# A change to a kernel

A Trainium2 kernel in Tile for eight cores. Each change is traced through the code before it is run; then its result is given, and at the end why.

## The inputs

From the reference program:

~~~python
D_MODEL = 1024
BATCH = 1
SEQ = 128
DEPTH = 1
DEC_BATCH = 1
DEC_SEQ = 1024
PAST_LEN = 128
GRID_W = 64
N_HEADS = 16
HEAD_DIM = 64
D_RWKV = N_HEADS * HEAD_DIM
D_CONV = D_MODEL
CONV_W = 3
D_DECAY_LORA = 64
D_AAA_LORA = 64
D_GATE_LORA = 128
D_FF = 4 * D_MODEL
N_BRANCH = 2
D_IN_PROJ = 3 * D_RWKV + 2 * D_DECAY_LORA + 2 * D_AAA_LORA + D_GATE_LORA + 3 * D_CONV + N_BRANCH * D_MODEL
EPS = 1e-6
LNX_EPS = 64e-5
kernel_name = 'bidir_rwkv7_shortconv_flow_step'
_drawn_inputs = setup_float32
def setup_float32(seed: int = 0) -> dict:
    key = jax.random.key(0)
    ks = jax.random.split(key, 32)
    def nrm(i, shape, scale):
        return scale * jax.random.normal(ks[i], shape, dtype=jnp.float32)
    st_shape = (DEC_BATCH, DEPTH, N_HEADS, HEAD_DIM, HEAD_DIM)
    return {
        'x_prompt': nrm(0, (BATCH, SEQ, D_MODEL), 1.0),
        'x_sample': nrm(1, (DEC_BATCH, DEC_SEQ, D_MODEL), 1.0),
        'state_rwkv_fwd': nrm(2, st_shape, 0.5),
        'state_rwkv_bwd': nrm(3, st_shape, 0.5),
        'c': nrm(4, (DEC_BATCH, D_MODEL), 1.0),
        'c_ctx': nrm(5, (D_MODEL,), 1.0),
        'norm1_g': 1.0 + nrm(6, (DEPTH, D_MODEL), 0.05),
        'norm2_g': 1.0 + nrm(7, (DEPTH, D_MODEL), 0.05),
        'w_ada': nrm(8, (DEPTH, D_MODEL, 6 * D_MODEL), 0.5 * D_MODEL ** -0.5),
        'b_ada': nrm(9, (DEPTH, 6 * D_MODEL), 0.02),
        'w_in': nrm(10, (DEPTH, D_MODEL, D_IN_PROJ), D_MODEL ** -0.5),
        'w0': -1.0 + nrm(11, (DEPTH, 2, D_RWKV), 0.3),
        'w2': nrm(12, (DEPTH, 2, D_DECAY_LORA, D_RWKV), 0.1),
        'a0': nrm(13, (DEPTH, 2, D_RWKV), 0.1),
        'a2': nrm(14, (DEPTH, 2, D_AAA_LORA, D_RWKV), 0.5 * D_AAA_LORA ** -0.5),
        'g2': nrm(15, (DEPTH, D_GATE_LORA, D_RWKV), D_GATE_LORA ** -0.5),
        'k_k': 0.85 + nrm(16, (DEPTH, D_RWKV), 0.05),
        'k_a': 1.0 + nrm(17, (DEPTH, D_RWKV), 0.05),
        'r_k': nrm(18, (DEPTH, N_HEADS, HEAD_DIM), 0.1),
        'lnx_w': 1.0 + nrm(19, (DEPTH, D_RWKV), 0.05),
        'lnx_b': nrm(20, (DEPTH, D_RWKV), 0.02),
        'conv_w': nrm(21, (DEPTH, CONV_W, D_CONV), CONV_W ** -0.5),
        'w_pa': nrm(22, (DEPTH, D_RWKV, D_MODEL), D_RWKV ** -0.5),
        'w_pb': nrm(23, (DEPTH, D_CONV, D_MODEL), D_CONV ** -0.5),
        'w_o': nrm(24, (DEPTH, D_MODEL, D_MODEL), D_MODEL ** -0.5),
        'w_ff1': nrm(25, (DEPTH, D_MODEL, D_FF), D_MODEL ** -0.5),
        'w_ff2': nrm(26, (DEPTH, D_FF, D_MODEL), D_FF ** -0.5),
        'final_norm_g': 1.0 + nrm(27, (D_MODEL,), 0.05),
    }
def setup_float32(seed=0):
    import zlib
    import numpy as np
    out = dict(_drawn_inputs(seed))
    spreads = {}
    factors = {'state_rwkv_fwd': 8.0,
     'state_rwkv_bwd': 8.0,
     'k_k': 22.925,
     'lnx_w': 8.0,
     'lnx_b': 42.744,
     'norm2_g': 3.048}
    for name, (base, spread) in spreads.items():
        noise = np.random.default_rng([zlib.crc32(name.encode()), seed]).standard_normal(out[name].shape)
        drawn = base * np.exp(spread * noise) if base else spread * noise
        out[name] = __import__('jax').numpy.asarray(drawn.astype(out[name].dtype))
    for name, factor in factors.items():
        out[name] = (out[name] * factor).astype(out[name].dtype)
    return out
def setup_inputs():
    return {k: jnp.asarray(v).astype(jnp.bfloat16) for k, v in setup_float32(0).items()}
~~~

## The kernel

This version passes the check below. Parts that the changes do not touch are left out, as marked.

~~~python
import math
from contextlib import ExitStack
import ml_dtypes
import numpy as np
from concourse import bass, mybir
from concourse.kernels.custom_comms.mesh import (
    tile_mesh_allgather_device,
    tile_mesh_alltoall_device,
)
BF = mybir.dt.bfloat16
F32 = mybir.dt.float32
AF = mybir.ActivationFunctionType
ALU = mybir.AluOpType
GROUPS = [list(range(8))]
AXES = ("core_a", "core_b", "hbm")
C0 = 0.5 * math.exp(-0.5)
LEVELS = (2, 4, 8, 16, 32)
def input_shard_spec():
    return {
        "x_prompt": (None, AXES, None),
        "x_sample": (None, AXES, None),
        "state_rwkv_fwd": (None, None, AXES, None, None),
# ... lines 23 to 37 left out
def _constants():
    i = np.arange(64)
    row, col = np.meshgrid(i, i, indexing="ij")
    parts, where, at = [], {}, 0
    def put(name, a):
        nonlocal at
        if a.shape[0] == 64:
            a = np.concatenate([a, a], 0)
        parts.append(a.astype(np.float32))
        where[name] = (at, a.shape[1])
        at += a.shape[1]
    put("ident", np.eye(128))
    put("eye2", np.eye(64))
    blk = np.kron(np.eye(2), np.ones((64, 64)))
    put("blk", blk)
    put("proj", np.eye(128) - blk / 64.0)
    put("ones", np.ones((128, 128)))
    for d in range(2):
        lt = (row < col) if d == 0 else (row > col)
        le = (row <= col) if d == 0 else (row >= col)
        put(f"amask{d}", np.concatenate([-1.0 * lt, 1.0 * le, -1.0 * lt, 1.0 * le], 1))
        own = (row == col + 1) & (col % 2 == 0) if d == 0 else (col == row + 1) & (row % 2 == 0)
        put(f"l0t{d}", own.T)
        for m in LEVELS:
            keep = np.array([c for c in range(64) if (c // m) % 2 == d])
            pair = (i[:, None] // (2 * m) == keep[None, :] // (2 * m)) & ((i[:, None] // m) % 2 == 1 - d)
            put(f"pm{d}_{m}", pair)
    return np.concatenate(parts, 1).astype(ml_dtypes.bfloat16), where
def kernel(tc, ins, outs):
# ... lines 67 to 69 left out
    with es:
        main = es.enter_context(tc.sbuf_pool(name="main", bufs=1))
        class Region:
            def __init__(self, lo, hi):
                self.at, self.hi = lo, hi
            def tile(self, shape, dt, name):
                n = int(np.prod(shape[1:])) * (4 if dt == F32 else 2)
                n = (n + 31) // 32 * 32
                t = main.tile(shape, dt, name=name, tag=name, offset=self.at)
                self.at += n
                assert self.at <= self.hi, (name, self.at, self.hi)
                return t
        A0, B0, C0_, P0, END = 0, 65536, 65536 + 49152, 65536 + 49152 + 65536, 212800
        sb = Region(P0, END)
# ... lines 84 to 88 left out
        def zps(shape, dt=F32):
            return pz.tile(shape, dt, tag="z", name="zps")
        def wps(shape, dt=F32):
            return pw.tile(shape, dt, tag="w", name="wps")
        def cps(shape, dt=F32):
            return pc.tile(shape, dt, tag="c", name="cps")
        pid = sync.partition_id()
        cnp, cw = _constants()
        cdram = nc.inline_tensor(cnp, name="consts")
        cst = sb.tile([128, cnp.shape[1]], BF, name="cst")
        def K(name):
            a, n = cw[name]
            return cst[:, a : a + n]
        vrow = [sb.tile([n, 128], BF, name=f"vrow{i}") for i, n in enumerate((22, 36))]
        vec = sb.tile([128, 72], F32, name="vec")
        eps6 = sb.tile([128, 1], F32, name="eps6")
        epsl = sb.tile([128, 1], F32, name="epsl")
        xT = sb.tile([128, 8, 144], BF, name="xT")
        modall = sb.tile([128, 48, 2], F32, name="modall")
        fng = sb.tile([128, 8], F32, name="fng")
        wada = se.tile([128, 8, 768], BF, name="wada")
        xs = se.tile([128, 1024], BF, name="xs")
        xp = se.tile([16, 1024], BF, name="xp")
        junk2 = se.tile([16, 1024], BF, name="junk2")
        wlo = se.tile([128, 8, 384], BF, name="wlo")
        xall = sx.tile([128, 8, 8, 144], BF, name="xall")
        xhT = se.tile([128, 8, 144], BF, name="xhT")
        xno = se.tile([128, 8, 144], BF, name="xno")
        wz = [(sx if g < 7 else sb).tile([128, 8, 128], BF, name=f"wz{g}") for g in range(8)]
        ET_ = mybir.EngineType
        start = ExitStack()
        start.enter_context(tc.manual_schedule(engines={ET_.SP, ET_.PE, ET_.DVE, ET_.Activation}))
        zero = se.tile([128, 512], BF, name="zero")
        dve.memset(zero[:], 0.0)
        for _ in range(10):
            pwarm = zps([128, 512])
            pe.matmul(pwarm[:], lhsT=zero[:, 0:128], rhs=zero[:], start=True, stop=True)
        ss = sb.tile([128, 2], F32, name="ss")
        dve.memset(ss[:], 1.0)
        dve.memset(eps6[:], 1e-6)
        dve.memset(epsl[:], 64e-5)
        ln_exp = "natural_log_exp_and_others"
        first = act.preload_act_table_set(ln_exp)
        sync.dma_start(out=cst[:, 0:128], in_=cdram[:, 0:128])
        sync.dma_start(out=xs[:], in_=ins["x_sample"][0])
        act.dma_start(out=xp[:], in_=ins["x_prompt"][0])
        w_in3 = ins["w_in"][0].rearrange("(a p) m -> p a m", p=128)
        rows = {}
        at = [0, 0]
        def vload(eng, half, name, ap, n):
            eng.dma_start(out=vrow[half][at[half] : at[half] + n, :], in_=ap)
            rows[name] = 32 * half + at[half]
            at[half] += n
        def by128(ap):
            return ap.rearrange("(a b) -> a b", b=128)
        w2s = sb.tile([128, 128], BF, name="w2s")
        a2s = sb.tile([128, 128], BF, name="a2s")
        g2s = sb.tile([128, 128], BF, name="g2s")
        stl = sb.tile([128, 2, 64], BF, name="stl")
# ... lines 148 to 165 left out
        def V(name, i=0, n=1):
            return vec[:, rows[name] + i : rows[name] + i + n]
        ident = K("ident")
        def vec_in(half):
            n = (22, 36)[half]
            pv = zps([128, 64], BF)
            pe.transpose(pv[:, 0:n], vrow[half][:, :], ident[0:n, 0:n])
            dve.tensor_copy(vec[:, 32 * half : 32 * half + n], pv[:, 0:n])
        vec_in(0)
        cth = sb.tile([128, 16], F32, name="cth")
# ... lines 176 to 180 left out
        sc = sb.tile([128, 8, 2], BF, name="sc")
# ... lines 182 to 187 left out
        junk = se.tile([128, 1024], BF, name="junk")
        act.activation(junk[:], xs[:], AF.Square, accum_out=ss[:, 0:1])
        dve.scalar_tensor_tensor(out=junk2[:], in0=xp[:], scalar=1.0, in1=xp[:], op0=ALU.mult, op1=ALU.mult, accum_out=ss[0:16, 1:2])
        rs = sb.tile([128, 2], F32, name="rs")
        act.activation(rs[:], ss[:], AF.Ln, bias=eps6[:], scale=1.0 / 1024)
        act.activation(rs[:], rs[:], AF.Exp, scale=-0.5)
        act.preload_act_table_set("exp_and_others")
        xsn = se.tile([128, 1024], BF, name="xsn")
        xpn = se.tile([16, 1024], BF, name="xpn")
        dve.tensor_scalar(out=xsn[:], in0=xs[:], scalar1=rs[:, 0:1], scalar2=None, op0=ALU.mult)
        dve.tensor_scalar(out=xpn[:], in0=xp[:], scalar1=rs[0:16, 1:2], scalar2=None, op0=ALU.mult)
        def xpose(dst, a, b):
            for k0 in (0, 4):
                pt = wps([128, 4, 256], BF)
                for k in range(4):
                    kt = k0 + k
                    pe.transpose(pt[:, k, 0:128], a[:, kt * 128 : kt * 128 + 128], ident)
                    pe.transpose(pt[:, k, 128:144], b[:, kt * 128 : kt * 128 + 128], ident[0:16, 0:16])
                if k0:
                    act.activation(dst[:, k0 : k0 + 4, :], pt[:, :, 0:144], AF.Copy)
                else:
                    dve.tensor_copy(dst[:, k0 : k0 + 4, :], pt[:, :, 0:144])
        xpose(xhT, xsn, xpn)
        pm = zps([128, 6, 2])
        for t in range(6):
            for kt in range(8):
                pe.matmul(pm[:, t, :], lhsT=wada[:, kt, t * 128 : t * 128 + 128], rhs=sc[:, kt, :], start=kt == 0, stop=kt == 7)
        mown = sb.tile([128, 6, 2], F32, name="mown")
        dve.tensor_tensor(out=mown[:], in0=pm[:], in1=V("b_ada", 0, 6).unsqueeze(2).to_broadcast([128, 6, 2]), op=ALU.add)
        with tc.collective(replica_groups=GROUPS, shared_outs=[xall[:], modall[:]], sems=5) as cc:
            sems = cc.sems
            def send(i):
                return cc.remote_dma_broadcast_einops(
                    xall[:, :, 2 * i : 2 * i + 2, :], xhT[:, 2 * i : 2 * i + 2, :], remote_sem=sems[i], repeat="R p k t -> S p R k t"
                )
            i0 = send(0)
            im = cc.remote_dma_broadcast_einops(
                modall[:].rearrange("p (r t) c -> p r (t c)", r=8), mown[:].rearrange("p t c -> p (t c)"), remote_sem=sems[4], repeat="R p f -> S p R f"
            )
            inc = [i0] + [send(i) for i in (1, 2, 3)]
# ... lines 228 to 230 left out
        zbase = [0, 1024, 2048, 4480, 5504, 3456, 6528, 7552]
        def wzload(g):
            sync.dma_start(out=wz[g][:], in_=w_in3[:, :, bass.ds(pid * 128 + zbase[g], 128)])
        vec_in(1)
        xpose(xT, xs, xp)
        dve.tensor_copy(wz[1][:, 0, 0:2], modall[:, 0, :])
        wzload(1)
        sync.dma_start(out=w2s[:], in_=ins["w2"][0].rearrange("d l m -> (d l) m"))
        sync.dma_start(out=a2s[:], in_=ins["a2"][0].rearrange("d l m -> (d l) m"))
        wzload(0)
        sync.dma_start(out=cst[:, 128:], in_=cdram[:, 128:])
        wzload(2)
        sync.dma_start(out=g2s[:], in_=ins["g2"][0])
        sync.dma_start(out=stl[:, 0, :], in_=ins["state_rwkv_fwd"][0, 0].rearrange("h v k -> (h v) k"))
        sync.dma_start(out=stl[:, 1, :], in_=ins["state_rwkv_bwd"][0, 0].rearrange("h v k -> (h v) k"))
        start.close()
        order_sp = ExitStack()
        order_sp.enter_context(tc.manual_schedule(engines={ET_.SP}))
        sh1, sc1, gt1, sh2, sc2, gt2 = [modall[:, 8 * j : 8 * j + 8, :] for j in range(6)]
        m1 = sb.tile([128, 8, 2], F32, name="m1")
        m2 = sb.tile([128, 8, 2], F32, name="m2")
        g1h = sb.tile([128, 8, 2], F32, name="g1h")
        dve.scalar_tensor_tensor(out=m1[:], in0=sc1, scalar=1.0, in1=V("g1", 0, 8).unsqueeze(2).to_broadcast([128, 8, 2]), op0=ALU.add, op1=ALU.mult)
        tok = [slice(0, 128), slice(128, 144)]
        def modulate(eng, out, in_, kt, s):
            if eng is act:
                act.activation(out, in_, AF.Identity, scale=m1[:, kt, s : s + 1], bias=sh1[:, kt, s : s + 1])
            else:
                eng.tensor_scalar(out=out, in0=in_, scalar1=m1[:, kt, s : s + 1], scalar2=sh1[:, kt, s : s + 1], op0=ALU.mult, op1=ALU.add)
        def mod_all(kts, r0, r1, engs):
            for kt, eng in zip(kts, engs):
                v = xall[:, r0:r1, kt, tok[0]]
                modulate(eng, v, v, kt, 0)
        def mod_prompt(kts, engs):
            for kt, eng in zip(kts, engs):
                v = xall[:, :, kt, tok[1]]
                modulate(eng, v, v, kt, 1)
        for kt in range(8):
# ... lines 269 to 272 left out
        lo = sb.tile([128, 3, 144], BF, name="lo")
        lo_at = sb.at
        loall = sb.tile([128, 8, 3, 144], BF, name="loall")
        def low_rank():
            pl = wps([128, 2, 144])
            pl1 = wps([128, 144])
            for j, o in ((0, pl[:, 0, :]), (1, pl1[:]), (2, pl[:, 1, :])):
                for kt in range(8):
                    pe.matmul(o, lhsT=wlo[:, kt, j * 128 : j * 128 + 128], rhs=xno[:, kt, :], start=kt == 0, stop=kt == 7)
            act.activation(lo[:, 0, :], pl[:, 0, :], AF.Tanh)
            last = act.activation(lo[:, 2, :], pl[:, 1, :], AF.Tanh, scale=0.5)
            dve.tensor_copy(lo[:, 1, :], pl1[:])
            tile_mesh_allgather_device(
                tc,
                loall[:].rearrange("p r j t -> p r (j t)"),
                lo[:].rearrange("p j t -> p (j t)"),
                "R p f -> S p R f",
                replica_groups=GROUPS,
            )
            pool.tensor_copy(wz[3][:, 0, 0:1], loall[:, 0, 2, 0:1])
            pool.tensor_scalar(out=loall[:, :, 2, :], in0=loall[:, :, 2, :], scalar1=0.5, scalar2=0.5, op0=ALU.mult, op1=ALU.add)
            for g in (3, 6, 7, 4, 5):
                wzload(g)
            sync.dma_start(out=wpb[:], in_=w3("w_pb"))
            return last
        r_base = Region(A0, A0 + 9216)
# ... lines 299 to 309 left out
        rT = r_base.tile([128, 1152], BF, name="rT")
        kT = r_base.tile([128, 1152], BF, name="kT")
        kkn = r_base.tile([128, 1152], BF, name="kkn")
        vT = r_base.tile([128, 1152], BF, name="vT")
        upad = r_conv.tile([128, 16, 66], BF, name="upad")
        ppad = r_conv.tile([128, 130], BF, name="ppad")
        cvo = r_conv.tile([128, 1152], BF, name="cvo")
        kk0 = r_kk.tile([128, 1152], BF, name="kk0")
        kks = r_kk.tile([128, 1152], BF, name="kks")
        lnt = r_kk.tile([128, 1152], F32, name="lnt")
        At = r_kk2.tile([128, 36, 64], BF, name="At")
        Kc = [r_kk2.tile([128, 18, 64], BF, name=f"Kc{d}") for d in range(2)]
        Bc, kd = [None, None], [None, None]
        for d, r in ((0, r_bk), (1, r_bk1)):
            Bc[d] = r.tile([128, 18, 64], BF, name=f"Bc{d}")
            kd[d] = r.tile([128, 1152], BF, name=f"kd{d}")
        th1 = [r_prep.tile([128, 18, 66], F32, name="th10"), r_th1.tile([128, 18, 66], F32, name="th11")]
        tha = [r_prep.tile([128, 1152], BF, name=f"tha{d}") for d in range(2)]
        cs = r_prep.tile([128, 18, 66], F32, name="cs")
        ET = r_prep.tile([128, 18, 66], BF, name="ET")
        EN = r_prep.tile([128, 18, 64], BF, name="EN")
        ag = r_prep.tile([128, 1152], BF, name="ag")
        bch = r_prep.tile([128, 1152], BF, name="bch")
        smk = r_hi.tile([128, 18, 66], BF, name="smk")
        cgs = r_hi.tile([128, 8, 3, 144], BF, name="cgs")
        kds_at = r_hi.at
        kds = r_hi.tile([128, 1152], BF, name="kds")
        gout = r_hi.tile([128, 1152], BF, name="gout")
        ccz = sb.tile([128, 1152], BF, name="ccz")
        cgr_at = sb.at
        cgr = sb.tile([128, 8, 3, 144], BF, name="cgr")
        xa_at = sb.at
        xa = sb.tile([128, 8, 144], BF, name="xa")
        xar = sb.tile([128, 8, 144], BF, name="xar")
        Pm = Region(B0 + 18432, B0 + 18432 + 6144).tile([128, 36, 64], BF, name="Pm")
        AR = [sm.tile([128, 18, 2, 64], BF, name=f"AR{d}") for d in range(2)]
        AMall = sm.tile([128, 4, 36, 64], BF, name="AM")
        AM = [AMall[:, j, :, :] for j in range(4)]
        BK = sm.tile([128, 2, 36, 64], BF, name="BK")
        Vt = sm.tile([128, 18, 64], BF, name="Vt")
        AkV = sm.tile([128, 36, 64], BF, name="AkV")
        Gt = sm.tile([128, 36, 64], BF, name="Gt")
        Xm = sm.tile([128, 36, 64], BF, name="Xm")
        Zm = sm.tile([128, 36, 64], BF, name="Zm")
        bon = sm.tile([128, 1152], BF, name="bon")
        PC = sm.tile([128, 36], F32, name="PC")
        sst = sm.tile([128, 20, 2, 64], BF, name="sst")
        Hm, Nm, MT, RG = Xm, AkV, AM[0], AM[2]
        def quad(h):
            return slice(64 * h, 64 * h + 64)
        def ch(t):
            return t[:].rearrange("p (c t) -> p c t", t=64)
        def zpieces(g, evac):
            def piece(r0, n):
                ps = zps([128, 2, 144])
                for kt in range(8):
                    pe.matmul(ps[:], lhsT=wz[g][:, kt, :], rhs=xall[:, r0 : r0 + n, kt, :], start=kt == 0, stop=kt == 7)
                evac(r0, n, ps)
            return [lambda r0=r0: piece(r0, 2) for r0 in (0, 2, 4, 6)]
        def sview(t, r0, n):
            a = r0 * 128 + (128 if r0 >= 4 else 0)
            return t[:, a : a + n * 128].rearrange("p (r t) -> p r t", r=n)
        def pview(t, r0, n):
            return t[:, 512 + r0 * 16 : 512 + (r0 + n) * 16].rearrange("p (r t) -> p r t", r=n)
        def ev_copy(dst):
            def ev(r0, n, ps):
                act.activation(sview(dst, r0, n), ps[:, 0:n, 0:128], AF.Copy)
                act.activation(pview(dst, r0, n), ps[:, 0:n, 128:144], AF.Copy)
            return ev
        tanhs = []
        def ev_copy_dve(dst):
            def ev(r0, n, ps):
                dve.tensor_copy(sview(dst, r0, n), ps[:, 0:n, 0:128])
                dve.tensor_copy(pview(dst, r0, n), ps[:, 0:n, 128:144])
            return ev
        def ev_gate(j):
            def ev(r0, n, ps):
                tanhs.append(act.activation(cgs[:, r0 : r0 + n, j, :], ps[:, 0:n, :], AF.Tanh, scale=0.5))
            return ev
        def ev_u(r0, n, ps):
            dve.tensor_tensor(out=sview(ccz, r0, n), in0=ps[:, 0:n, 0:128], in1=sview(ccz, r0, n), op=ALU.mult)
            dve.tensor_tensor(out=pview(ccz, r0, n), in0=ps[:, 0:n, 128:144], in1=pview(ccz, r0, n), op=ALU.mult)
        def ev_cb(r0, n, ps):
            dve.tensor_tensor(out=cgs[:, r0 : r0 + n, 0, 0:128], in0=ps[:, 0:n, 0:128], in1=sview(cvo, r0, n), op=ALU.mult)
            dve.tensor_tensor(out=cgs[:, r0 : r0 + n, 0, 128:144], in0=ps[:, 0:n, 128:144], in1=pview(cvo, r0, n), op=ALU.mult)
        halves = ((0, 0), (8, 640))
        def rows8(t, col):
            return t[:, col : col + 512].rearrange("p (c t) -> p c t", t=64)
        def conv_in():
            for c, col in halves:
                pool.tensor_copy(upad[:, c : c + 8, 1:65], rows8(ccz, col))
            pool.tensor_copy(ppad[:, 1:129], ccz[:, 512:640])
        def conv_tap(j):
            if j == 1:
                dve.tensor_scalar(out=cvo[:], in0=ccz[:], scalar1=V("cw", 1), scalar2=None, op0=ALU.mult)
                return
            for c, col in halves:
                dve.tensor_scalar(out=rows8(kds, col), in0=upad[:, c : c + 8, j : j + 64], scalar1=V("cw", j), scalar2=None, op0=ALU.mult)
            dve.tensor_scalar(out=kds[:, 512:640], in0=ppad[:, j : j + 128], scalar1=V("cw", j), scalar2=None, op0=ALU.mult)
            dve.tensor_tensor(out=cvo[:], in0=cvo[:], in1=kds[:], op=ALU.add)
        def w3(name):
            return ins[name][0].rearrange("(a p) m -> p a m", p=128)
        wpb = Region(C0_ - 16384, C0_).tile([128, 8, 1024], BF, name="wpb")
        wpa = Region(B0, B0 + 16384).tile([128, 8, 1024], BF, name="wpa")
        wo = Region(B0 + 16384, B0 + 32768).tile([128, 8, 1024], BF, name="wo")
        wf1 = [Region(A0 + 8192 * kt, B0).tile([128, 4096], BF, name=f"wf1_{kt}") for kt in range(8)]
        wf2 = [Region(C0_ + 8192 * i, P0).tile([128, 4, 1024], BF, name=f"wf2_{i}") for i in range(8)]
        def mm1152(lhsT, rhs_sample, rhs_prompt):
            for i in range(2):
                a = wps([128, 512])
                pe.matmul(a[:], lhsT=lhsT, rhs=rhs_sample(i), start=True, stop=True)
                yield a, slice(640 * i, 640 * i + 512)
            b = wps([128, 128])
            pe.matmul(b[:], lhsT=lhsT, rhs=rhs_prompt, start=True, stop=True)
            yield b, slice(512, 640)
        def mmflat(lhsT, t):
            return mm1152(lhsT, lambda i: t[:, 640 * i : 640 * i + 512], t[:, 512:640])
        def lora_mm(wt, d, j):
            rows_ = slice(64 * d, 64 * d + 64)
            return mm1152(
                wt[rows_, :],
                lambda i: loall[rows_, 4 * i : 4 * i + 4, j, 0:128],
                loall[rows_, :, j, 128:144],
            )
        hw0 = sb.tile([128, 4], F32, name="hw0")
        dve.tensor_scalar(out=hw0[:, 0:2], in0=V("w0", 0, 2), scalar1=0.5, scalar2=None, op0=ALU.mult)
        dve.tensor_scalar(out=hw0[:, 2:4], in0=V("a0", 0, 2), scalar1=0.5, scalar2=None, op0=ALU.mult)
        kah = sb.tile([128, 2], F32, name="kah")
        dve.tensor_scalar(out=kah[:, 0:1], in0=V("k_a"), scalar1=0.5, scalar2=None, op0=ALU.mult)
        dve.tensor_scalar(out=kah[:, 1:2], in0=V("k_a"), scalar1=-0.5, scalar2=1.0, op0=ALU.mult, op1=ALU.add)
        pool.memset(smk[:], 1.0)
        pool.memset(smk[:, :, 0:1], 0.0)
        pool.memset(smk[:, :, 65:66], 0.0)
        pool.memset(Pm[:], 0.0)
        def lora_act(d):
            for p, s in lora_mm(w2s, d, 0):
                act.activation(th1[d][:, s.start // 64 : s.stop // 64, 1:65], p[:].rearrange("p (c t) -> p c t", t=64), AF.Tanh, bias=hw0[:, d : d + 1], scale=0.5)
            for p, s in lora_mm(a2s, d, 1):
                last = act.activation(tha[d][:, s], p[:], AF.Tanh, bias=hw0[:, 2 + d : 3 + d], scale=0.5)
            return last
        def prep_a(d):
            t = th1[d]
            dve.tensor_scalar(out=t[:, :, 1:65], in0=t[:, :, 1:65], scalar1=1.0, scalar2=None, op0=ALU.add)
            f = lambda t: t[:].rearrange("p c t -> p (c t)")[:, :: (1 if d == 0 else -1)]
            dve.tensor_tensor_scan(out=f(cs), data0=f(smk), data1=f(t), initial=0.0, op0=ALU.mult, op1=ALU.add)
            act.activation(ET[:], cs[:], AF.Exp, scale=-C0)
            act.activation(EN[:], cs[:, :, 1:65], AF.Exp, scale=C0)
            for u0, u1, s0 in halfspan[d]:
                act.activation(PC[:, u0:u1], cs[:, s0 : s0 + u1 - u0, 64 if d == 0 else 1], AF.Exp, scale=-C0)
        def prep_b(d):
            dve.tensor_scalar(out=ag[:], in0=tha[d][:], scalar1=kah[:, 0:1], scalar2=kah[:, 1:2], op0=ALU.mult, op1=ALU.add)
            dve.tensor_tensor(out=kd[d][:], in0=kT[:], in1=ag[:], op=ALU.mult)
            dve.tensor_scalar(out=ag[:], in0=tha[d][:], scalar1=0.5, scalar2=0.5, op0=ALU.mult, op1=ALU.add)
        def prep_c(d):
            o = 2 * d
            dve.tensor_tensor(out=bch[:], in0=kkn[:], in1=ag[:], op=ALU.mult)
            dve.tensor_tensor(out=AR[d][:, :, 0, :], in0=ch(kkn), in1=ET[:, :, o : o + 64], op=ALU.mult)
            dve.tensor_tensor(out=Bc[d][:], in0=ch(bch), in1=EN[:], op=ALU.mult)
            dve.tensor_tensor(out=AR[d][:, :, 1, :], in0=ch(rT), in1=ET[:, :, 1:65], op=ALU.mult)
            dve.tensor_tensor(out=Kc[d][:], in0=ch(kd[d]), in1=EN[:], op=ALU.mult)
        halfspan = [[(0, 10, 0), (20, 28, 10)], [(10, 20, 8), (28, 36, 0)]]
        unit = [None] * 36
# ... lines 472 to 479 left out
        def slot(c):
            return c if c < 8 else c + 2 if c < 16 else c - 8
        def uc(d, c):
            return uof[(d, slot(c))]
        def pairmm(p, q_lhsT, q_rhs, start=True, stop=True):
            for h in range(2):
                q = quad(h)
                pe.matmul(p(q), lhsT=q_lhsT(q), rhs=q_rhs(q), start=start, stop=stop)
# ... lines 488 to 500 left out
        def am(u0, u1, part):
            return [lambda u=u: st_AM(u, min(4, u1 - u), part) for u in range(u0, u1, 4)]
# ... lines 503 to 518 left out
        def st_Z0(a, b):
            d = unit[a][0]
            n = b - a
            dve.tensor_tensor(out=Zm[:, a:b, :], in0=AM[0][:, a:b, :], in1=K(f"l0t{d}").unsqueeze(1).to_broadcast([128, n, 64]), op=ALU.mult)
            dve.tensor_tensor(out=Zm[:, a:b, :], in0=Zm[:, a:b, :], in1=K("eye2").unsqueeze(1).to_broadcast([128, n, 64]), op=ALU.add)
        def st_X0(u0, u1):
            n = u1 - u0
            p = wps([128, 5, 64], BF)
            for i in range(n):
                for h in range(2):
                    q = quad(h)
                    pe.transpose(p[q, i, :], Zm[q, u0 + i, :], ident[q, q])
            act.activation(Xm[:, u0:u1, :], p[:, 0:n, :], AF.Copy)
        def half(t, m, e):
            return t.rearrange("p u (b e m) -> p u b e m", e=2, m=m)[:, :, :, e, :]
        def half1(t, m, e):
            return t.rearrange("p (b e m) -> p b e m", e=2, m=m)[:, :, e, :]
        def blocks(t, m):
            return t.rearrange("p u (b m) -> p u b m", m=m)
# ... lines 538 to 571 left out
        def st_AkV(u0, u1):
            n = u1 - u0
            p = wps([128, 5, 64])
            for i in range(n):
                u = u0 + i
                pairmm(lambda q: p[q, i, :], lambda q: AM[2][q, u, :], lambda q: Vt[q, unit[u][1], :])
            act.activation(AkV[:, u0:u1, :], p[:, 0:n, :], AF.Copy)
        def st_GH(u0, u1):
            n = u1 - u0
            p = wps([128, 5, 64])
            for i in range(n):
                u = u0 + i
                pairmm(lambda q: p[q, i, :], lambda q: Zm[q, u, :], lambda q: At[q, u, :])
            act.activation(Gt[:, u0:u1, :], p[:, 0:n, :], AF.Copy, scale=-1.0)
            p2 = wps([128, 5, 64])
            for i in range(n):
                u = u0 + i
                pairmm(lambda q: p2[q, i, :], lambda q: Zm[q, u, :], lambda q: AkV[q, u, :])
            act.activation(Hm[:, u0:u1, :], p2[:, 0:n, :], AF.Copy)
# ... lines 591 to 596 left out
            dve.tensor_tensor(out=MT[:, u0:u1, :], in0=p[:, 0:n, :], in1=K("eye2").unsqueeze(1).to_broadcast([128, n, 64]), op=ALU.add)
# ... lines 598 to 603 left out
        def st_RG(u0, u1):
            n = u1 - u0
            d, s0 = unit[u0]
            p = wps([128, 5, 64])
            pairmm(lambda q: p[q, 0:n, :], lambda q: ident[q, q], lambda q: AR[d][q, s0 : s0 + n, 1, :], True, False)
            for i in range(n):
                u = u0 + i
                pairmm(lambda q: p[q, i, :], lambda q: Gt[q, u, :], lambda q: AM[1][q, u, :], False, i == n - 1)
            act.activation(RG[:, u0:u1, :], p[:, 0:n, :], AF.Copy)
        def bonus_in():
            dve.tensor_tensor(out=kds[:], in0=kd[0][:], in1=kd[1][:], op=ALU.add)
            dve.tensor_tensor(out=kds[:], in0=kds[:], in1=rT[:], op=ALU.mult)
            dve.tensor_scalar(out=kds[:], in0=kds[:], scalar1=V("r_k"), scalar2=None, op0=ALU.mult)
        def bonus():
            for p, s in mmflat(K("blk"), kds):
                dve.tensor_tensor(out=bon[:, s], in0=p[:], in1=vT[:, s], op=ALU.mult)
        def do_gout():
            for p, s in mm1152(g2s[:], lambda i: loall[:, 4 * i : 4 * i + 4, 2, 0:128], loall[:, :, 2, 128:144]):
                act.activation(gout[:, s], p[:], AF.Copy)
        def vtm():
            for c0 in (0, 10):
                p = wps([128, 8, 64])
                for c in range(c0, c0 + 8):
                    pairmm(lambda q: p[q, c - c0, :], lambda q: ch(vT)[q, c, :], lambda q: K("proj")[q, q])
                act.activation(Vt[:, c0 : c0 + 8, :], p[:], AF.Copy)
            p = wps([128, 2, 64], BF)
            for c in (8, 9):
                for h in range(2):
                    q = quad(h)
                    pe.transpose(p[q, c - 8, :], ch(vT)[q, c, :], ident[q, q])
            dve.tensor_copy(Vt[:, 8:10, :], p[:])
        def chain(d, c, s_in, s_out):
            u = uc(d, c)
            p = cps([128, 64])
            pairmm(lambda q: p[q, :], lambda q: MT[q, u, :], lambda q: s_in[q, :])
            dve.scalar_tensor_tensor(out=s_out, in0=p[:], scalar=PC[:, u : u + 1], in1=Nm[:, u, :], op0=ALU.mult, op1=ALU.add)
        def state_in(d, c):
            if c < 16:
                return sst[:, c if d == 0 else 15 - c, d, :]
            first = 16 + d
            return None if c == first else Nm[:, uc(d, first), :]
        def run_y(tag, chunks, views, gviews):
# ... lines 646 to 662 left out
            ysq = r_ln.tile([128, w], BF, name=f"ysq{tag}")
            yc = r_ln.tile([128, w], BF, name=f"yc{tag}")
            lrs = r_ln.tile([128, w], F32, name=f"lrs{tag}")
            py = p[:, 0:n, :].rearrange("p c t -> p (c t)")
            if not centred:
                wkv = r_ln.tile([128, w], BF, name=f"wkv{tag}")
# ... lines 669 to 695 left out
        def new_states():
# ... lines 697 to 702 left out
            so = r_so.tile([128, 2, 64], BF, name="so")
            dve.tensor_copy(so[:], pst[:])
            sog = r_so.tile([128, 8, 2, 64], BF, name="sog")
# ... lines 706 to 709 left out
        def states_out(sog):
            for d in range(2):
                sync.dma_start(out=outs[2 + d][0, 0].rearrange("(r h) v k -> (h v) r k", r=8), in_=sog[:, :, d, :])
        mT = r_lo.tile([128, 8, 144], BF, name="mT")
        tb = r_lo.tile([128, 8, 144], BF, name="tb")
        def pb_steps():
            for j0, n in ((0, 3), (3, 3), (6, 2)):
                ps = zps([128, 3, 144])
                for j in range(j0, j0 + n):
                    for kt in range(8):
                        pe.matmul(ps[:, j - j0, :], lhsT=wpb[:, kt, j * 128 : j * 128 + 128], rhs=cgr[:, kt, 0, :], start=kt == 0, stop=kt == 7)
                        if kt % 2:
                            yield
                dve.scalar_tensor_tensor(out=tb[:, j0 : j0 + n, :], in0=cgr[:, j0 : j0 + n, 2, :], scalar=1.0, in1=ps[:, 0:n, :], op0=ALU.add, op1=ALU.mult)
        def run(pieces):
            for p in pieces:
                p()
        with tc.manual_schedule(engines={mybir.EngineType.PE}):
            lo4, hi4 = (0, 1, 2, 3), (4, 5, 6, 7)
            mod_all(lo4, 0, 8, (dve, dve, dve, act))
            mod_prompt(lo4, (dve, dve, dve, dve))
            lo_tanh = low_rank()
            with tc.issue_after(lo_tanh.ins):
                second = act.preload_act_table_set(ln_exp)
            mod_all(hi4, 0, 4, (dve, dve, dve, act))
            mod_prompt(hi4, (dve, dve, dve, act))
            mod_all(hi4, 4, 8, (dve, dve, dve, act))
            for d in range(2):
                pool.memset(th1[d][:, :, 0:1], 0.0)
                pool.memset(th1[d][:, :, 65:66], 0.0)
            run(zpieces(1, ev_copy(kT)))
            dve.tensor_scalar(out=kk0[:], in0=kT[:], scalar1=V("k_k"), scalar2=None, op0=ALU.mult)
            dve.tensor_tensor(out=kks[:], in0=kk0[:], in1=kk0[:], op=ALU.mult)
            zr = zpieces(0, ev_copy_dve(rT))
            zr.pop(0)()
            for p, s in mmflat(K("blk"), kks):
                with tc.issue_after(second.ins):
                    act.activation(lnt[:, s], p[:], AF.Ln)
            act.activation(lnt[:], lnt[:], AF.Exp, scale=-0.5)
            lora_act(0)
            zr.pop(0)()
            prep_a(0)
            lora_act(1)
            dve.scalar_tensor_tensor(out=kkn[:], in0=lnt[:], scalar=1e6, in1=kk0[:], op0=ALU.min, op1=ALU.mult)
            prep_b(0)
            run(zr)
            run(zpieces(2, ev_copy(vT)))
            prep_c(0)
            zc = zpieces(3, ev_copy(ccz)) + zpieces(6, ev_gate(1))
            zc.pop(0)()
            vtm()
            run(am(0, 10, 0))
            prep_a(1)
            run(am(0, 10, 1))
            prep_b(1)
            prep_c(1)
# ... lines 766 to 781 left out
            def levels(groups, fill):
                for m in LEVELS:
                    for g in groups:
                        st_P(*g, m)
                    if fill:
                        run(fill.pop(0))
                    for g in groups:
                        st_XZ(*g, m)
                    if fill:
                        run(fill.pop(0))
                for f in fill:
                    run(f)
            def of(f, *groups):
                return [lambda g=g: f(*g) for g in groups]
# ... lines 796 to 821 left out
            def step(i):
                for d in range(2):
                    chain(d, i if d == 0 else 15 - i, sst[:, i, d, :], sst[:, i + 1, d, :])
            def prompt_step():
                for d in range(2):
                    chain(d, 17 - d, Nm[:, uc(d, 16 + d), :], sst[:, 19, d, :])
            def steps(*ii):
                return [lambda i=i: step(i) for i in ii]
            f1 = ins["w_ff1"][0].rearrange("(a p) m -> p a m", p=128)
            def f1load(kt):
                sync.dma_start(out=wf1[kt][:], in_=f1[:, kt, :])
            def f2load(i):
                sync.dma_start(out=wf2[i][:], in_=w3("w_ff2")[:, 4 * i : 4 * i + 4, :])
            def gates_out():
                tile_mesh_alltoall_device(
                    tc, cgr[:].rearrange("p r j t -> p r (j t)"), cgs[:].rearrange("p r j t -> p r (j t)"), replica_groups=GROUPS
                )
                pool.tensor_copy(wpa[:, 0, 0:1], cgr[:, 0, 0, 0:1])
                sync.dma_start(out=wpa[:], in_=w3("w_pa"))
                f1load(0)
# ... lines 842 to 864 left out
            def advance():
                for g_ in list(pend):
                    try:
                        next(g_)
                    except StopIteration:
                        pend.remove(g_)
            def chunk_out(r0, r1):
                return xa[:, r0:r1, 0:128]
# ... lines 873 to 905 left out
        sh2b = sb.tile([128, 8, 2], BF, name="sh2b")
# ... lines 907 to 910 left out
        def proj(w, rhs, nk, ncol, ev):
            for j0 in range(0, ncol, 3):
                n = min(3, ncol - j0)
                ps = zps([128, 3, 144])
                for j in range(n):
                    for kt in range(nk):
                        pe.matmul(ps[:, j, :], lhsT=w(kt)[:, (j0 + j) * 128 : (j0 + j) * 128 + 128], rhs=rhs(kt), start=kt == 0, stop=kt == nk - 1)
                ev(j0, n, ps[:, 0:n, :])
        def ev_a(j0, n, ps):
            dve.scalar_tensor_tensor(out=mT[:, j0 : j0 + n, :], in0=cgr[:, j0 : j0 + n, 1, :], scalar=1.0, in1=ps, op0=ALU.add, op1=ALU.mult)
            dve.tensor_tensor(out=mT[:, j0 : j0 + n, :], in0=mT[:, j0 : j0 + n, :], in1=tb[:, j0 : j0 + n, :], op=ALU.add)
        proj(lambda kt: wpa[:, kt, :], lambda kt: xar[:, kt, :], 8, 8, ev_a)
        x1 = r_cg.tile([128, 8, 144], F32, name="x1")
        sq = r_sq.tile([128, 8, 144], BF, name="sq")
        def resid(dst, base, gate, then):
            def ev(j0, n, ps):
                for j in range(n):
                    for s in range(2):
                        dve.scalar_tensor_tensor(out=dst[:, j0 + j, tok[s]], in0=ps[:, j, tok[s]], scalar=gate[:, j0 + j, s : s + 1], in1=base[:, j0 + j, tok[s]], op0=ALU.mult, op1=ALU.add)
                act.activation(sq[:, j0 : j0 + n, :], dst[:, j0 : j0 + n, :], AF.Square)
                then(j0, n)
            return ev
        def rownorm(dst):
            ps = zps([128, 144])
            for kt in range(8):
                pe.matmul(ps[:], lhsT=K("ones"), rhs=sq[:, kt, :], start=kt == 0, stop=kt == 7)
            act.activation(dst[:], ps[:], AF.Ln, bias=eps6[:], scale=1.0 / 1024)
            act.activation(dst[:], dst[:], AF.Exp, scale=-0.5)
        y1 = r_cg.tile([128, 8, 144], BF, name="y1")
        def scaled(j0, n):
            for j in range(j0, j0 + n):
                act.activation(y1[:, j, tok[0]], x1[:, j, tok[0]], AF.Copy, scale=m2[:, j, 0:1])
                pool.tensor_scalar(out=y1[:, j, tok[1]], in0=x1[:, j, tok[1]], scalar1=m2[:, j, 1:2], scalar2=None, op0=ALU.mult)
        proj(lambda kt: wo[:, kt, :], lambda kt: mT[:, kt, :], 8, 8, resid(x1, xT, g1h, scaled))
        rs2 = r_xa.tile([128, 144], F32, name="rs2")
        rownorm(rs2)
        xn2 = r_lo.tile([128, 8, 144], BF, name="xn2")
        for k0 in (0, 4):
# ... lines 949 to 953 left out
        hT = r_pb.tile([128, 32, 144], BF, name="hT")
        def ev_f1(j0, n, ps):
            act.activation(hT[:, j0 : j0 + n, :], ps, AF.Relu)
            dve.tensor_tensor(out=hT[:, j0 : j0 + n, :], in0=hT[:, j0 : j0 + n, :], in1=hT[:, j0 : j0 + n, :], op=ALU.mult)
        proj(lambda kt: wf1[kt], lambda kt: xn2[:, kt, :], 8, 32, ev_f1)
        x2 = r_pa.tile([128, 8, 144], F32, name="x2")
        yT = r_pa.tile([128, 8, 144], BF, name="yT")
        ys = r_pa.tile([128, 1024], BF, name="ys")
        r_out = Region(A0, B0)
        ysg = r_out.tile([128, 8, 1024], BF, name="ysg")
        yo = r_out.tile([128, 8, 1024], BF, name="yo")
        ypg = r_out.tile([128, 8, 8, 16], BF, name="ypg")
        ypk = r_out.tile([128, 8, 8, 16], BF, name="ypk")
        yps = r_out.tile([128, 1024], BF, name="yps")
        yp = r_out.tile([128, 8, 16], BF, name="yp")
        rsg = r_out.tile([128, 8], F32, name="rsg")
        rsc = r_out.tile([128, 1], F32, name="rsc")
        rsp = r_out.tile([128, 16], F32, name="rsp")
# ... lines 972 to 974 left out
            def piece_out(j0, n):
                for j in range(j0, j0 + n):
                    act.activation(yT[:, j, :], x2[:, j, :], AF.Copy, scale=V("fng", j))
                po = wps([128, 4, 128], BF)
                for j in range(n):
                    pe.transpose(po[:, j, :], yT[:, j0 + j, 0:128], ident)
                cols = slice(128 * j0, 128 * (j0 + n))
                dve.tensor_copy(ys[:, cols], po[:, 0:n, :].rearrange("p k t -> p (k t)"))
                sent.append(cc.remote_dma_broadcast_einops(ysg[:, :, cols], ys[:, cols], remote_sem=s_y, repeat="R p f -> S p R f"))
# ... lines 984 to 1010 left out
        for kt in range(8):
# ... lines 1012 to 1015 left out
~~~

## The check

Each version is built for the chip and then run in the instruction-level simulator with its race detector on. The run must end, and the outputs must be finite and agree with the reference within bounds. A version can fail by a data race, a semaphore race, a deadlock, NaN or inf, wrong values, a read of memory that it has not written, or a refusal by the build. The simulator fills memory that was never written with NaN and refuses most reads of bytes that still belong to an earlier tile. Tile gives a tile its slot at its first write; tiles of one tag take their slots in the order in which the code first writes them, while other ready work may be reordered; a deadlock over slots is found when the kernel is built.

## Change 1, to the kernel above

~~~diff
--- before.py
+++ after.py
@@ -47,9 +47,9 @@
         where[name] = (at, a.shape[1])
         at += a.shape[1]
     put("ident", np.eye(128))
-    put("eye2", np.eye(64))
     blk = np.kron(np.eye(2), np.ones((64, 64)))
     put("blk", blk)
+    put("eye2", np.eye(64))
     put("proj", np.eye(128) - blk / 64.0)
     put("ones", np.ones((128, 128)))
     for d in range(2):
@@ -120,16 +120,18 @@
         start.enter_context(tc.manual_schedule(engines={ET_.SP, ET_.PE, ET_.DVE, ET_.Activation}))
         zero = se.tile([128, 512], BF, name="zero")
         dve.memset(zero[:], 0.0)
-        for _ in range(10):
+        def warm(n):
             pwarm = zps([128, 512])
-            pe.matmul(pwarm[:], lhsT=zero[:, 0:128], rhs=zero[:], start=True, stop=True)
+            for _ in range(n):
+                pe.matmul(pwarm[:], lhsT=zero[:, 0:128], rhs=zero[:], start=True, stop=True)
+        warm(10)
         ss = sb.tile([128, 2], F32, name="ss")
         dve.memset(ss[:], 1.0)
         dve.memset(eps6[:], 1e-6)
         dve.memset(epsl[:], 64e-5)
         ln_exp = "natural_log_exp_and_others"
         first = act.preload_act_table_set(ln_exp)
-        sync.dma_start(out=cst[:, 0:128], in_=cdram[:, 0:128])
+        sync.dma_start(out=cst[:, 0:256], in_=cdram[:, 0:256])
         sync.dma_start(out=xs[:], in_=ins["x_sample"][0])
         act.dma_start(out=xp[:], in_=ins["x_prompt"][0])
         w_in3 = ins["w_in"][0].rearrange("(a p) m -> p a m", p=128)
@@ -196,8 +198,10 @@
         xpn = se.tile([16, 1024], BF, name="xpn")
         dve.tensor_scalar(out=xsn[:], in0=xs[:], scalar1=rs[:, 0:1], scalar2=None, op0=ALU.mult)
         dve.tensor_scalar(out=xpn[:], in0=xp[:], scalar1=rs[0:16, 1:2], scalar2=None, op0=ALU.mult)
-        def xpose(dst, a, b):
+        def xpose(dst, a, b, then=None):
             for k0 in (0, 4):
+                if k0 and then is not None:
+                    then()
                 pt = wps([128, 4, 256], BF)
                 for k in range(4):
                     kt = k0 + k
@@ -207,13 +211,15 @@
                     act.activation(dst[:, k0 : k0 + 4, :], pt[:, :, 0:144], AF.Copy)
                 else:
                     dve.tensor_copy(dst[:, k0 : k0 + 4, :], pt[:, :, 0:144])
-        xpose(xhT, xsn, xpn)
         pm = zps([128, 6, 2])
-        for t in range(6):
-            for kt in range(8):
-                pe.matmul(pm[:, t, :], lhsT=wada[:, kt, t * 128 : t * 128 + 128], rhs=sc[:, kt, :], start=kt == 0, stop=kt == 7)
+        def modulation():
+            for t in range(6):
+                for kt in range(8):
+                    pe.matmul(pm[:, t, :], lhsT=wada[:, kt, t * 128 : t * 128 + 128], rhs=sc[:, kt, :], start=kt == 0, stop=kt == 7)
+            dve.tensor_tensor(out=mown[:], in0=pm[:], in1=V("b_ada", 0, 6).unsqueeze(2).to_broadcast([128, 6, 2]), op=ALU.add)
         mown = sb.tile([128, 6, 2], F32, name="mown")
-        dve.tensor_tensor(out=mown[:], in0=pm[:], in1=V("b_ada", 0, 6).unsqueeze(2).to_broadcast([128, 6, 2]), op=ALU.add)
+        warm(14)
+        xpose(xhT, xsn, xpn, modulation)
         with tc.collective(replica_groups=GROUPS, shared_outs=[xall[:], modall[:]], sems=5) as cc:
             sems = cc.sems
             def send(i):
@@ -238,11 +244,6 @@
         sync.dma_start(out=w2s[:], in_=ins["w2"][0].rearrange("d l m -> (d l) m"))
         sync.dma_start(out=a2s[:], in_=ins["a2"][0].rearrange("d l m -> (d l) m"))
         wzload(0)
-        sync.dma_start(out=cst[:, 128:], in_=cdram[:, 128:])
-        wzload(2)
-        sync.dma_start(out=g2s[:], in_=ins["g2"][0])
-        sync.dma_start(out=stl[:, 0, :], in_=ins["state_rwkv_fwd"][0, 0].rearrange("h v k -> (h v) k"))
-        sync.dma_start(out=stl[:, 1, :], in_=ins["state_rwkv_bwd"][0, 0].rearrange("h v k -> (h v) k"))
         start.close()
         order_sp = ExitStack()
         order_sp.enter_context(tc.manual_schedule(engines={ET_.SP}))
@@ -289,8 +290,13 @@
                 "R p f -> S p R f",
                 replica_groups=GROUPS,
             )
-            pool.tensor_copy(wz[3][:, 0, 0:1], loall[:, 0, 2, 0:1])
+            pool.tensor_copy(wz[2][:, 0, 0:1], loall[:, 0, 2, 0:1])
             pool.tensor_scalar(out=loall[:, :, 2, :], in0=loall[:, :, 2, :], scalar1=0.5, scalar2=0.5, op0=ALU.mult, op1=ALU.add)
+            wzload(2)
+            sync.dma_start(out=cst[:, 256:], in_=cdram[:, 256:])
+            sync.dma_start(out=g2s[:], in_=ins["g2"][0])
+            sync.dma_start(out=stl[:, 0, :], in_=ins["state_rwkv_fwd"][0, 0].rearrange("h v k -> (h v) k"))
+            sync.dma_start(out=stl[:, 1, :], in_=ins["state_rwkv_bwd"][0, 0].rearrange("h v k -> (h v) k"))
             for g in (3, 6, 7, 4, 5):
                 wzload(g)
             sync.dma_start(out=wpb[:], in_=w3("w_pb"))
@@ -431,6 +437,8 @@
                 lambda i: loall[rows_, 4 * i : 4 * i + 4, j, 0:128],
                 loall[rows_, :, j, 128:144],
             )
+        blkr = sb.tile([128, 128], BF, name="blkr")
+        dve.tensor_scalar(out=blkr[:], in0=K("blk"), scalar1=V("r_k"), scalar2=None, op0=ALU.mult)
         hw0 = sb.tile([128, 4], F32, name="hw0")
         dve.tensor_scalar(out=hw0[:, 0:2], in0=V("w0", 0, 2), scalar1=0.5, scalar2=None, op0=ALU.mult)
         dve.tensor_scalar(out=hw0[:, 2:4], in0=V("a0", 0, 2), scalar1=0.5, scalar2=None, op0=ALU.mult)
@@ -449,7 +457,7 @@
             return last
         def prep_a(d):
             t = th1[d]
-            dve.tensor_scalar(out=t[:, :, 1:65], in0=t[:, :, 1:65], scalar1=1.0, scalar2=None, op0=ALU.add)
+            (dve, pool)[d].tensor_scalar(out=t[:, :, 1:65], in0=t[:, :, 1:65], scalar1=1.0, scalar2=None, op0=ALU.add)
             f = lambda t: t[:].rearrange("p c t -> p (c t)")[:, :: (1 if d == 0 else -1)]
             dve.tensor_tensor_scan(out=f(cs), data0=f(smk), data1=f(t), initial=0.0, op0=ALU.mult, op1=ALU.add)
             act.activation(ET[:], cs[:], AF.Exp, scale=-C0)
@@ -459,10 +467,10 @@
         def prep_b(d):
             dve.tensor_scalar(out=ag[:], in0=tha[d][:], scalar1=kah[:, 0:1], scalar2=kah[:, 1:2], op0=ALU.mult, op1=ALU.add)
             dve.tensor_tensor(out=kd[d][:], in0=kT[:], in1=ag[:], op=ALU.mult)
-            dve.tensor_scalar(out=ag[:], in0=tha[d][:], scalar1=0.5, scalar2=0.5, op0=ALU.mult, op1=ALU.add)
+            pool.tensor_scalar(out=tha[d][:], in0=tha[d][:], scalar1=0.5, scalar2=0.5, op0=ALU.mult, op1=ALU.add)
         def prep_c(d):
             o = 2 * d
-            dve.tensor_tensor(out=bch[:], in0=kkn[:], in1=ag[:], op=ALU.mult)
+            dve.tensor_tensor(out=bch[:], in0=kkn[:], in1=tha[d][:], op=ALU.mult)
             dve.tensor_tensor(out=AR[d][:, :, 0, :], in0=ch(kkn), in1=ET[:, :, o : o + 64], op=ALU.mult)
             dve.tensor_tensor(out=Bc[d][:], in0=ch(bch), in1=EN[:], op=ALU.mult)
             dve.tensor_tensor(out=AR[d][:, :, 1, :], in0=ch(rT), in1=ET[:, :, 1:65], op=ALU.mult)
@@ -611,11 +619,10 @@
                 pairmm(lambda q: p[q, i, :], lambda q: Gt[q, u, :], lambda q: AM[1][q, u, :], False, i == n - 1)
             act.activation(RG[:, u0:u1, :], p[:, 0:n, :], AF.Copy)
         def bonus_in():
-            dve.tensor_tensor(out=kds[:], in0=kd[0][:], in1=kd[1][:], op=ALU.add)
+            pool.tensor_tensor(out=kds[:], in0=kd[0][:], in1=kd[1][:], op=ALU.add)
             dve.tensor_tensor(out=kds[:], in0=kds[:], in1=rT[:], op=ALU.mult)
-            dve.tensor_scalar(out=kds[:], in0=kds[:], scalar1=V("r_k"), scalar2=None, op0=ALU.mult)
         def bonus():
-            for p, s in mmflat(K("blk"), kds):
+            for p, s in mmflat(blkr[:], kds):
                 dve.tensor_tensor(out=bon[:, s], in0=p[:], in1=vT[:, s], op=ALU.mult)
         def do_gout():
             for p, s in mm1152(g2s[:], lambda i: loall[:, 4 * i : 4 * i + 4, 2, 0:128], loall[:, :, 2, 128:144]):
@@ -728,9 +735,8 @@
             lo4, hi4 = (0, 1, 2, 3), (4, 5, 6, 7)
             mod_all(lo4, 0, 8, (dve, dve, dve, act))
             mod_prompt(lo4, (dve, dve, dve, dve))
-            lo_tanh = low_rank()
-            with tc.issue_after(lo_tanh.ins):
-                second = act.preload_act_table_set(ln_exp)
+            low_rank()
+            warm(3)
             mod_all(hi4, 0, 4, (dve, dve, dve, act))
             mod_prompt(hi4, (dve, dve, dve, act))
             mod_all(hi4, 4, 8, (dve, dve, dve, act))
@@ -741,19 +747,22 @@
             dve.tensor_scalar(out=kk0[:], in0=kT[:], scalar1=V("k_k"), scalar2=None, op0=ALU.mult)
             dve.tensor_tensor(out=kks[:], in0=kk0[:], in1=kk0[:], op=ALU.mult)
             zr = zpieces(0, ev_copy_dve(rT))
-            zr.pop(0)()
+            run(zr[0:2])
+            lora_tanh = lora_act(0)
+            with tc.issue_after(lora_tanh.ins):
+                second = act.preload_act_table_set(ln_exp)
             for p, s in mmflat(K("blk"), kks):
                 with tc.issue_after(second.ins):
                     act.activation(lnt[:, s], p[:], AF.Ln)
             act.activation(lnt[:], lnt[:], AF.Exp, scale=-0.5)
-            lora_act(0)
-            zr.pop(0)()
             prep_a(0)
-            lora_act(1)
             dve.scalar_tensor_tensor(out=kkn[:], in0=lnt[:], scalar=1e6, in1=kk0[:], op0=ALU.min, op1=ALU.mult)
             prep_b(0)
-            run(zr)
-            run(zpieces(2, ev_copy(vT)))
+            run(zr[2:])
+            zv = zpieces(2, ev_copy(vT))
+            run(zv[0:2])
+            lora_act(1)
+            run(zv[2:])
             prep_c(0)
             zc = zpieces(3, ev_copy(ccz)) + zpieces(6, ev_gate(1))
             zc.pop(0)()
~~~

### Trace

1. The diff, hunk by hunk.
 - `_constants`: "blk" now precedes "eye2" in `cst`.
 - `warm(n)`: one `zps` tile takes n matmuls; the first DMA of `cst` takes 256 columns.
 - `xpose(..., then)`, `modulation()`, `warm(14)`: PE and DVE order, tiles `pm`, `mown`, tags z and w.
 - SP loads of `wz2`, `cst` rest, `g2s`, `stl` move from the start phase into `low_rank`; the gate copy goes to `wz[2]` instead of `wz[3]`.
 - `blkr` is added in `sb`.
 - `prep_a(1)` add, the second affine of `prep_b` and the `kds` sum go to Pool.
 - `bonus` uses `blkr`.
 - `warm(3)` follows `low_rank`; `lora_act(0)` moves before the `Ln`, `lora_act(1)` between the pieces of `vT`; `second` hangs on `lora_tanh`.

2. Constants. `put("ident")` gives 0..127, `put("blk")` 128..255, "eye2" 256..319, "proj" 320..447, "ones" 448..575. Each direction adds 256+64+5*32=480 columns, so the total is 1536. `K` looks up `where`, so names follow the move. "blk" has 128 rows and is not doubled. The DMAs `cst[:, 0:256]` and `cst[:, 256:]` cover everything. Is anything beyond 255 read before `low_rank` in the code? The printed readers there use `ident` and, new, `K("blk")`, both in the first DMA. "eye2", "proj" and "ones" are read only in stages called later.

3. `warm`. `pwarm` is [128,512] F32, 2048 bytes, one bank. Trips 1, 5 and 10 all write it with `start=True, stop=True`. The Trainium skill's PSUM page says matmuls start and complete in program order, so the rewrites are ordered. Nobody reads the tile, so nothing waits for it except its release.

4. `zps` order. `pm = zps(...)` is called before `warm(14)`, but its first write is in `modulation`, after the `pwarm` writes. A slot comes at the first write, and PE is in manual order, so `pwarm` takes its slot, then `pm`. `pwarm` depends on no later reader and `pm` is read by the `mown` add. No slot cycle arises.

5. `xpose(xhT, xsn, xpn, modulation)`. Trip k0=0: eight transposes, then the DVE copy. Trip k0=4: `then()` puts 48 matmuls on PE and the `mown` add on DVE, then eight transposes and the ACT copy. DVE order is copy, `mown`; PE order agrees. `mown` is bound before the call, so the closure resolves. The `mown` send and the `xhT` sends follow the call in the code. The other call, `xpose(xT, xs, xp)`, gets `then=None`.

6. `zero` read by `warm(3)`. Its bytes in `se` are 12288+2048*3+6144+2304*2 = 29184..30208. `se` is presumably reused by working tiles (the region lines are left out). Could another tile have taken those bytes? `zero` now has accessors up to `warm(3)`, so its release depends on them. A later tile's first write then waits. Does PE wait for such a tile before `warm(3)`? PE does only `low_rank` there, reading `wlo`, `xno`; nothing overlapping can be required first. This delays at most a memset.

7. `wz2` and `Pm`. `Pm` is at B0+18432, 6144 bytes. `xall` takes 18432 bytes of `sx` and each `wz` 2048, so if `sx` starts at B0 (that line is left out), `Pm` covers `wz0`, `wz1`, `wz2` exactly. `wz2` was first written in the start phase; now its first write is `pool.tensor_copy(wz[2][:, 0, 0:1], loall...)`, behind `pool.memset(Pm[:], 0.0)` in the code. If `Pm` took its slot first, `wz2` would wait for the readers of `Pm`, which sit behind `zpieces(2)` on PE: a deadlock. Can `Pm` go first?

8. `Pm` also overlaps `wz1`, first written by `dve.tensor_copy(wz[1]...)`, and `wz0`, by `wzload(0)`, both in the start phase. The last readers of `wz0` are `run(zr[2:])`. On PE these come after `lora_act(0)`, whose matmuls read `loall`. So `Pm` has no room until after the allgather and after `zr[2:]`. The `wz2` copy needs only `loall` and free bytes, so it is ready before `wz0` is released; the tags differ and Pool is not in manual order, so ready work may pass the blocked memset. The expected order is `wz2`, then `Pm` after all three are read. This rests on a waiting `Pm` not reserving its bytes, which no printed line settles.

9. SP order now: `wzload(1)`, `w2s`, `a2s`, `wzload(0)`, then in `low_rank` `wzload(2)` behind the Pool copy, `cst` rest, `g2s`, `stl`, `wz3,6,7,4,5`, `wpb`. Does the allgather or anything PE runs before it need a load behind `wzload(2)`? `low_rank` reads `wlo`, `xno`; `zpieces(1)` and `zr` read `wz1`, `wz0`; `lora_act(0)` reads `w2s`, `a2s`; `mmflat` reads "blk". All their loads are ahead on SP or from the start phase. The first user of `wz2` is `zv`, after that. The dropped copy into `wz[3]` only delayed its load; the DMA writes the whole tile.

10. `blkr` space. `sb` holds 212800-180224 = 32576 bytes. Printed tiles in order: `cst` 3072, `vrow` 512, `vec` 288, eps 64, `xT` 2304, `modall` 384, `fng` 32, `wz7` 2048 (8704); `ss` 32, `w2s/a2s/g2s` 768, `stl` 256, `cth` 64, `sc` 32, `rs` 32, `mown` 64 (9952); `m1,m2,g1h` 192, `lo` 864, `loall` 6912, `ccz` 2304, `cgr` 6912, `xa,xar` 4608 (31744); `blkr` 256, `hw0` 32, `kah` 32, `sh2b` 32 give 32096. 480 bytes remain for tiles on left-out lines, which cannot be counted.

11. `blkr` values. `V("r_k")` is in `vec`, filled by `vec_in(0)` or `vec_in(1)`, both earlier. The matmul contracts over partitions, so scaling row k of "blk" by `r_k[k]` equals scaling row k of `kds`. The dropped multiply is thereby replaced; only a bf16 rounding moves.

12. Pool work. `th1[1]`, `tha`, `kds`, `kd` are SBUF, so Pool may touch them. `prep_b`: `ag` reads `tha` first, then Pool rewrites `tha` in place with 0.5, 0.5, then `bch` reads it; the tile dependencies order DVE, Pool, DVE. The rewritten `tha` equals the old second `ag`, also bf16. No printed later line wants the raw `tha`. In `prep_a(1)` the scan reads `t` after Pool's add.

13. ACT. `lora_act` already returns `last`, so `lora_tanh.ins` exists. `second` follows that `Tanh`, each `Ln` follows `second`, and no `Tanh` of `lora_act(0)` needs `second`. `Tanh` of `lora_act(1)` after the table switch: the ScalarE page says a load is placed before every activation that needs one. PE order puts `lora_act(0)` before `mmflat(kks)`; `kks` needs only `kT`. The `zr[0:2]`, `zr[2:]` and `zv` slices cover four pieces each, once.

14. Weighing. No certain fault appears. The riskiest new access is the late first write of `wz2` under `Pm`; it closes on `run(zr[2:])` reading `wz0` only after `lora_act(0)` has `loall`. The remaining risks are that slot order, a deadlock if otherwise, and the 480 bytes of `sb`. A pass is forecast.

Verdict before the run: it passes the check (chance of passing: 76 in 100).

### Result

The version deadlocked.

~~~text
concourse.bass_interp.DeadlockException: Deadlock detected!
Tile upad_356 (needed by I-1164, InstMemset from kernel.py::805) is waiting for a slot of tag 'upad' (without tag= or offset=, a tile's tag is its name) of pool 'main' (bufs=1); live tiles on the bytes of that tag's free slots: rT_352.
Tile ppad_357 (needed by I-1165, InstMemset from kernel.py::806) is waiting for a slot of tag 'ppad' (without tag= or offset=, a tile's tag is its name) of pool 'main' (bufs=1); live tiles on the bytes of that tag's free slots: kT_353, rT_352.
Tile wz2_127 (needed by I-477, InstTensorCopy from kernel.py::293) is waiting for a slot of tag 'wz2' (without tag= or offset=, a tile's tag is its name) of pool 'main' (bufs=1); live tiles on the bytes of that tag's free slots: Pm_386.
If tiles on the same bytes must be live at the same time, give one of them other bytes, for example with offset= or a larger ring window.
Core 0, ins I-478, InstTensorScalarPtr from kernel.py::294 deadlocked waiting for instruction I-477, InstTensorCopy from kernel.py::293 to complete in instruction I-478
Core 0, ins I-479, InstDMACopy from kernel.py::239 deadlocked waiting for instruction I-477, InstTensorCopy from kernel.py::293 to complete in instruction I-479
Core 0, ins I-480, InstDMACopy from kernel.py::296 deadlocked waiting for instruction I-479, InstDMACopy from kernel.py::239 to start in instruction I-480
Core 0, ins I-481, InstDMACopy from kernel.py::297 deadlocked waiting for instruction I-480, InstDMACopy from kernel.py::296 to start in instruction I-481
Core 0, ins I-482, InstDMACopy from kernel.py::298 deadlocked waiting for instruction I-481, InstDMACopy from kernel.py::297 to start in instruction I-482
Core 0, ins I-483, InstDMACopy from kernel.py::299 deadlocked waiting for instruction I-482, InstDMACopy from kernel.py::298 to start in instruction I-483
[cut]
~~~

## Trying a fix

Step 7 found this: `wz2_127`, needed by I-477, waits under `Pm_386`. First writes on shared bytes keep program order, so step 8's escape is closed. The `Pm` memset must follow `low_rank()` in the code, which keeps the late load of `wz2`.

~~~diff
--- before.py
+++ after.py
@@ -449,5 +449,4 @@
         pool.memset(smk[:, :, 0:1], 0.0)
         pool.memset(smk[:, :, 65:66], 0.0)
-        pool.memset(Pm[:], 0.0)
         def lora_act(d):
             for p, s in lora_mm(w2s, d, 0):
@@ -737,4 +736,5 @@
             mod_prompt(lo4, (dve, dve, dve, dve))
             low_rank()
+            pool.memset(Pm[:], 0.0)
             warm(3)
             mod_all(hi4, 0, 4, (dve, dve, dve, act))
~~~

With the memset behind `low_rank()`, the first write of `wz2` comes first in program order, and `Pm` then waits for the last reads of `wz0`, `wz1` and `wz2`, as in the passing version. The other tiles first written in `low_rank` lie off the bytes of `Pm` by the printed sizes. The patch adds no bytes. The risk left is a second fault hidden behind this deadlock, in the new ACT order or the later constants. Chance of passing: 84 in 100.

The patched version passed the check.

The pass confirms the ring and the cure; the patched version was not run on a chip. No part of the change and no overlap is given up. "must follow `low_rank()`" is too strong: inside it, behind the copy into `wz[2]`, would also keep that order. The forecast's "by the printed sizes" and its waits for `wz0` and `wz1` also rest on the left-out start of `sx`.

## Why change 1 failed

Tiles placed by offset on overlapping bytes keep their first writes in program order, each waiting for the last use of those written earlier; this is settled from the tools' source. On an engine that is not in manual order, ready work may pass a blocked instruction elsewhere, but not across such a pair. Before the change the start phase wrote the weight tile ahead of the memset, so the memset was the one that waited. After it the copy into `wz[2]` had to wait for the last use of `Pm`, which on PE comes behind the pieces of `zpieces(2)` that need `wz2`. The lines that read `Pm` are left out; the message that names `Pm_386` and the pass of the patch bear this ring out.

On a chip. The build stops while the instructions are being ordered, so no program exists and nothing reaches a chip.

The trace in hindsight. Step 7 found the real ring: "If `Pm` took its slot first, `wz2` would wait for the readers of `Pm`". Step 8 talked it away. It argued that the `wz2` copy is "ready before `wz0` is released", and so "The expected order is `wz2`, then `Pm`". Being ready earlier was treated as being given the bytes earlier; code order decides between tiles on shared bytes, whatever their tags.

Step 7 also took the size of the region for that of the tile: `Pm` is 36\*64\*2 = 4608 bytes, so on its assumed base it covers `wz0`, `wz1` and only the first 512 bytes of `wz2`, not all three exactly. The overlap with `wz2` remains.

The printed code was enough for a warning: `pool.memset(Pm[:], 0.0)` stands ahead of the call of `low_rank()`. Step 8 noted that its order rested on an unsettled point, yet step 14 still forecast a pass. The other fear of step 14, space in `sb`, did not come true: the patched version passes with the same tiles there.

To carry over. When a change moves a tile's first write later, list every tile on the same bytes whose first write now comes ahead of it in the code. Such an order is safe if the last use of that tile can come without the moved tile; it is a deadlock if that use must wait for the moved tile's write or its readers. An input-free memset that stands early in the code, for readers that run late, is an easy one to miss.
